# A change to a kernel

A Trainium2 kernel in raw Bass. Each change is traced through the code before it is run; then its result is given, and at the end why.

## The inputs

From the reference program:

~~~python
D_MODEL = 2048
BATCH = 1
SEQ = 512
DEPTH = 1
HEAD_DIM = 64
ATTN_HEADS = 16
ATTN_KV_HEADS = 4
ATTN_GROUP = ATTN_HEADS // ATTN_KV_HEADS
ATTN_WIDTH = ATTN_HEADS * HEAD_DIM
KV_WIDTH = ATTN_KV_HEADS * HEAD_DIM
WINDOW = 128
BLOCK = 128
RWKV_HEADS = 16
RWKV_HEAD_SIZE = 64
RWKV_WIDTH = RWKV_HEADS * RWKV_HEAD_SIZE
DECAY_RANK = 64
ICLR_RANK = 64
VRES_RANK = 32
GATE_RANK = 160
SHIFT_WIDTH = 3 * RWKV_WIDTH + DECAY_RANK + ICLR_RANK + GATE_RANK
FFN_HIDDEN = -(-8 * D_MODEL // (3 * 256)) * 256
IN_SPLITS = (ATTN_WIDTH, KV_WIDTH, KV_WIDTH, SHIFT_WIDTH, D_MODEL, D_MODEL)
N_IN = sum(IN_SPLITS)
NORM_EPS = 1e-5
LNX_EPS = 64e-5
kernel_name = 'hybrid_swa_sink_alibi_rwkv7_gated_swiglu'
_drawn_inputs = setup_inputs
def setup_inputs(seed: int = 0) -> dict:
    key = jax.random.key(seed)
    ks = jax.random.split(key, 32)
    L, D, C = DEPTH, D_MODEL, RWKV_WIDTH
    def nrm(k, shape, scale):
        return jax.random.normal(k, shape, jnp.float32) * scale
    def uni(k, shape, lo, hi):
        return jax.random.uniform(k, shape, jnp.float32, lo, hi)
    return {
        'x': nrm(ks[0], (BATCH, SEQ, D), 1.0),
        'norm_mix': 1.0 + nrm(ks[1], (L, D), 0.02),
        'norm_ffn': 1.0 + nrm(ks[2], (L, D), 0.02),
        'norm_final': 1.0 + nrm(ks[3], (D,), 0.02),
        'w_in': nrm(ks[4], (L, D, N_IN), D ** -0.5),
        'attn_sinks': nrm(ks[5], (L, ATTN_HEADS), 0.5),
        'tshift_mix': uni(ks[6], (L, SHIFT_WIDTH), 0.0, 1.0),
        'decay_up': nrm(ks[7], (L, DECAY_RANK, C), 0.1 * DECAY_RANK ** -0.5),
        'decay_bias': uni(ks[8], (L, C), -5.0, 1.0),
        'iclr_up': nrm(ks[9], (L, ICLR_RANK, C), 0.1 * ICLR_RANK ** -0.5),
        'iclr_bias': nrm(ks[10], (L, C), 0.1),
        'gate_up': nrm(ks[11], (L, GATE_RANK, C), GATE_RANK ** -0.5),
        'k_k': 0.85 + nrm(ks[12], (L, C), 0.05),
        'k_a': 1.0 + nrm(ks[13], (L, C), 0.05),
        'r_k': nrm(ks[14], (L, RWKV_HEADS, RWKV_HEAD_SIZE), 0.1),
        'lnx_w': 1.0 + nrm(ks[15], (L, C), 0.02),
        'lnx_b': nrm(ks[16], (L, C), 0.02),
        'vres_down': nrm(ks[17], (L - 1, D, VRES_RANK), D ** -0.5),
        'vres_mix': uni(ks[18], (L - 1, VRES_RANK), 0.0, 1.0),
        'vres_up': nrm(ks[19], (L - 1, VRES_RANK, C), VRES_RANK ** -0.5),
        'vres_bias': 1.0 + nrm(ks[20], (L - 1, C), 0.1),
        'w_branch_attn': nrm(ks[21], (L, ATTN_WIDTH, D), ATTN_WIDTH ** -0.5),
        'w_branch_rwkv': nrm(ks[22], (L, C, D), C ** -0.5),
        'w_out': nrm(ks[23], (L, D, D), D ** -0.5),
        'ffn_gate': nrm(ks[24], (L, D, FFN_HIDDEN), D ** -0.5),
        'ffn_up': nrm(ks[25], (L, D, FFN_HIDDEN), D ** -0.5),
        'ffn_down': nrm(ks[26], (L, FFN_HIDDEN, D), FFN_HIDDEN ** -0.5),
    }
def setup_inputs(seed=0):
    import zlib
    import numpy as np
    out = dict(_drawn_inputs(seed))
    spreads = {}
    factors = {'norm_mix': 4.288,
     'norm_ffn': 13.488,
     'norm_final': 25.405,
     'attn_sinks': 154.244,
     'decay_up': 22.786,
     'iclr_up': 4.41,
     'iclr_bias': 4.307,
     'k_k': 45.403,
     'k_a': 3.442,
     'lnx_w': 64.0,
     'lnx_b': 64.0}
    for name, (base, spread) in spreads.items():
        noise = np.random.default_rng([zlib.crc32(name.encode()), seed]).standard_normal(out[name].shape)
        drawn = base * np.exp(spread * noise) if base else spread * noise
        out[name] = __import__('jax').numpy.asarray(drawn.astype(out[name].dtype))
    for name, factor in factors.items():
        out[name] = (out[name] * factor).astype(out[name].dtype)
    return out
~~~

## The kernel

This version passes the check below. Parts that the changes do not touch are left out, as marked.

~~~python
import math
from contextlib import ExitStack
import numpy as np
import concourse.bass as bass
from concourse import mybir
P = 128
D_MODEL, T_SEQ = 2048, 512
KD = D_MODEL // P
HEADS, HD = 16, 64
KV_HEADS = 4
GROUP = HEADS // KV_HEADS
WIDTH = HEADS * HD
KV_WIDTH = KV_HEADS * HD
PAIRS = WIDTH // P
BLOCK = 128
OPERAND_ALIGN = 1024
NB = T_SEQ // BLOCK
CHUNK = 64
LEVELS = 5
BASE = 8
BASE_LEVELS = 2
SOLVE_LEVELS = LEVELS - BASE_LEVELS
assert BASE == 2 << BASE_LEVELS
HALF = P // 2
LAMBDA = math.exp(-0.5)
DECAY_RANK, ICLR_RANK, GATE_RANK = 64, 64, 160
FFN_HIDDEN = -(-8 * D_MODEL // (3 * 256)) * 256
GROUPS_F = 4
FG = FFN_HIDDEN // P // GROUPS_F
NORM_EPS, LNX_EPS = 1e-5, 64e-5
POOL_OUT = 6
OUT_PARTS = ((6, 9), (0, 3), (9, 12), (3, 6), (12, 16))
assert sum(b - a for a, b in OUT_PARTS) == KD
HALF_T = T_SEQ // 2
SLOT = KD * P
DSLOT = FG * P
QUARTER = SLOT // 4
LOW_PIECES = 4
STAGES = KV_HEADS // 2
ATT_TILES = 2 + GROUP
LOW0 = STAGES * ATT_TILES
N_LOW = 3
RW0 = LOW0 + N_LOW
RW_TILES = 7
# ... lines 45 to 47 left out
FGRP = 2 * FG + KD
C_MUK, C_MUR, C_MUV, C_DB, C_IB, C_KK, C_KA, C_RK, C_LW, C_LB = range(10)
NCST = 10
UNITS = 2 * NB
VECTOR_LOW = 4
ATT_FILL = ({"first": 8, "scores": 4, "probs0": 4, "probs1": 4, "out": 10},
            {"first": 8, "scores": 2, "probs0": 2, "probs1": 2, "out": 4})
FILL_TILE0 = (ATT_TILES, LOW0, RW0)
for _g in range(STAGES):
    assert (NB * (sum(ATT_FILL[_g].values()) - ATT_FILL[_g]["first"]) + ATT_FILL[_g]["first"]
            == (FILL_TILE0[_g + 1] - FILL_TILE0[_g]) * KD)
FILL = {"prep": 4, "tok": 3, "gram": 2, "solve": 3, "base": 7, "level_a": 2, "level_b": 1, "join_a": 2, "join_b": 2,
# ... lines 60 to 64 left out
def index(i, per, off):
    return i * per + off, off % 2, i * (per // 2) + off // 2
def first_piece(s, q):
    return 2 * q + s + 1 if q < 2 else 5 + s
def ffn_index(g, i, off):
    off += FFN0
    return g * FGRP + i * 2 + off, off % 2, g * (FGRP // 2) + i + off // 2
class Arena:
    def __init__(self, nc, at):
        self.nc, self.at = nc, at
    def __call__(self, name, shape, dt=mybir.dt.float32):
        size = int(np.prod(shape)) * (1 if dt == mybir.dt.uint8 else 4)
        t = self.nc.alloc_sbuf_tensor_at(name, [P] + list(shape), dt, offset=self.at)
        self.at += -(-size // 32) * 32
        return t
def build_layer(nc, xT, w_slots, w_ups, w_gu, w_down, norms, pair_cst, low_mu,
                sinks, consts, scan_lq, level_masks, att_cst, out):
    f32, f32r, u8 = mybir.dt.float32, mybir.dt.float32r, mybir.dt.uint8
    ALU, ACT = mybir.AluOpType, mybir.ActivationFunctionType
    AX = mybir.AxisListType.X
    MUL, ADD, SUB = ALU.mult, ALU.add, ALU.subtract
    V, A, PE = nc.vector, nc.scalar, nc.tensor
    gates_dram = nc.dram_tensor("gates_dram", (4 * PAIRS, P, T_SEQ), f32, kind="Internal").ap()
    y_dram = nc.dram_tensor("y_dram", (2 * PAIRS, P, T_SEQ), f32, kind="Internal").ap()
    x2_dram = nc.dram_tensor("x2_dram", (KD, P, T_SEQ), f32, kind="Internal").ap()
# ... lines 90 to 93 left out
    keep = Arena(nc, -(-small.at // OPERAND_ALIGN) * OPERAND_ALIGN)
    raw = [keep(f"raw{s}", [SLOT]) for s in range(2)]
    whi = [keep(f"whi{s}", [SLOT], f32r) for s in range(2)]
    wlo = [keep(f"wlo{s}", [SLOT], f32r) for s in range(2)]
# ... lines 98 to 107 left out
    X = start("X", [KD, T_SEQ])
    sq = [start(f"sq{i}", [T_SEQ]) for i in range(5)]
    sqsum = start("sqsum", [T_SEQ])
    qkv = Arena(nc, front.at)
    qT = [qkv(f"qT{g}", [GROUP, T_SEQ]) for g in range(STAGES)]
    vtok = [qkv(f"vtok{g}", [NB, P]) for g in range(STAGES)]
    assert qkv.at <= start.at
    att = Arena(nc, start.at)
    kT = [att(f"kT{g}", [T_SEQ]) for g in range(STAGES)]
    vT = [att(f"vT{g}", [T_SEQ]) for g in range(STAGES)]
    pT = att("pT", [2, 2, T_SEQ])
# ... lines 119 to 147 left out
    Y = rw("Y", [2, NB, P])
# ... lines 149 to 155 left out
    S, SA = rw("S", [P]), rw("SA", [P])
# ... lines 157 to 185 left out
    assert ffn.at <= merged_end
    assert max(rw.at, att.at, early.at, late.at, fend.at) <= nc.sbuf_usable_end
    with ExitStack() as ctx:
        def sem(name):
            return ctx.enter_context(nc.semaphore(name))
        dense = [ctx.enter_context(nc.psum_tensor(f"dense{i}", [P, T_SEQ], f32)) for i in range(2)]
        R = [ctx.enter_context(nc.psum_tensor(f"work{i}", [P, T_SEQ], f32)) for i in range(6)]
        RX, RW, RP = (R[3], R[2]), R[4], (R[5], R[0])
        RL = (R[2], R[0])
        raw_loaded = [sem(f"raw_loaded{s}") for s in range(2)]
        hi_ready, lo_ready = sem("hi_ready"), sem("lo_ready")
        first_raw = [sem(f"first_raw{s}") for s in range(2)]
        first_hi, first_lo, warm = sem("first_hi"), sem("first_lo"), sem("warm")
        tile_done = sem("tile_done")
        evacuated = sem("evacuated")
        cst_loaded, att_loaded, rw_loaded = sem("cst_loaded"), sem("att_loaded"), sem("rw_loaded")
        norms_loaded = sem("norms_loaded")
        x_loaded = [sem(f"x_loaded{g}") for g in range(KD // 2)]
        sq_ready, ss_done = sem("sq_ready"), sem("ss_done")
        sq_used = sem("sq_used")
        ms_ready, rms_ready = sem("ms_ready"), sem("rms_ready")
        h_hi_ready, h_lo_ready = sem("h_hi_ready"), sem("h_lo_ready")
        low_ready, shifted = sem("low_ready"), sem("shifted")
        vt_done, vtok_ready = sem("vt_done"), sem("vtok_ready")
        scores_done, stats_ready, exp_done = sem("scores_done"), sem("stats_ready"), sem("exp_done")
        probs_ready, pt_done, pt_read = sem("probs_ready"), sem("pt_done"), sem("pt_read")
        pv_done, pv_read = sem("pv_done"), sem("pv_read")
        yatt_stored = sem("yatt_stored")
        ups_loaded = [sem(f"ups_loaded{s}") for s in range(2)]
        cp_ready, ups_done, up_read = sem("cp_ready"), sem("ups_done"), sem("up_read")
# ... lines 216 to 228 left out
        join_w_done, join_x_done, join_done = sem("join_w_done"), sem("join_x_done"), sem("join_done")
        join_w_read, join_x_read, join_read = sem("join_w_read"), sem("join_x_read"), sem("join_read")
        g_seen, join_seen = sem("g_seen"), sem("join_seen")
        spread_ready, spread_done, base_ready = (
            sem("spread_ready"), sem("spread_done"), sem("base_ready"))
        m1_done, rhs_ready, m2_done, u_ready = (
            sem("m1_done"), sem("rhs_ready"), sem("m2_done"), sem("u_ready"))
        m3_done, s_ready, sa_ready = sem("m3_done"), sem("s_ready"), sem("sa_ready")
        y_done, y_read = sem("y_done"), sem("y_read")
        var_done, var_read, var_root = sem("var_done"), sem("var_read"), sem("var_root")
        y_fin, y_stored = sem("y_fin"), sem("y_stored")
        gate_ready, gate_stored = sem("gate_ready"), [sem(f"gate_stored{s}") for s in range(2)]
        ystage_loaded = [sem(f"ystage_loaded{h}") for h in range(PAIRS)]
        yb_hi, attn_lo, rwkv_lo = sem("yb_hi"), sem("attn_lo"), sem("rwkv_lo")
        gin_loaded = [sem(f"gin_loaded{s}") for s in range(2)]
        attn_half, merge_read = sem("attn_half"), sem("merge_read")
        mrg_ready, m_hi_ready, m_lo_ready = sem("mrg_ready"), sem("m_hi_ready"), sem("m_lo_ready")
        xin_loaded = [sem(f"xin_loaded{s}") for s in range(2)]
        bank_read = sem("bank_read")
        x2_ready, x2sq_ready, x2_hi, x2_lo, acc_ready = (
            sem("x2_ready"), sem("x2sq_ready"), sem("x2_hi"), sem("x2_lo"), sem("acc_ready"))
        x2_stored = [sem(f"x2_stored{s}") for s in range(2)]
        ss2_done, ms2_ready, rms2_ready = sem("ss2_done"), sem("ms2_ready"), sem("rms2_ready")
        resid_loaded = sem("resid_loaded")
        gate_n_ready, silu_ready, hid_ready, g_hi_ready, g_lo_ready = (
# ... lines 254 to 265 left out
        def first_key(b):
            return 0 if b else BLOCK
        def g_bank(w):
            return ((R[3], R[4]), (R[5], R[0]))[w % 2][w // 2 % 2]
        def by_block(ap):
            return ap.rearrange("p (t n) -> p t n", t=NB)
        def of_head(bank, e):
            return bank[0:CHUNK, e * NB * CHUNK:(e + 1) * NB * CHUNK].rearrange(
                "p (t n) -> p t n", t=NB)
        def R_half(bank):
            return bank[:, 0:NB * HALF].rearrange("p (t n) -> p t n", t=NB)
        def second_halves(ap, level):
            dims = "p t" if len(ap.shape) == 3 else "p"
            split = ap.rearrange(f"{dims} (g two n) -> {dims} g two n", two=2, n=2 << level)
            return split[:, :, :, 1, :] if len(ap.shape) == 3 else split[:, :, 1, :]
        def wide(ap, n):
            return ap.unsqueeze(1).to_broadcast([P, n, ap.shape[-1]])
        def tile_of(buf, m):
            return buf[:, m, :] if isinstance(m, int) else buf[:, bass.ds(m, 1), :].rearrange(
                "p a n -> p (a n)")
        class Fill:
            def __init__(self, step, counts=FILL):
                self.pos, self.step, self.counts = 0, step, counts
            def __call__(self, place):
                for _ in range(self.counts[place]):
                    self.step(self.pos // KD, self.pos % KD)
                    self.pos += 1
        block = ctx.enter_context(nc.Block())
        @block.sync
        def _(sp):
            def load(ix, src=None, cols=SLOT):
                n, s, _ = ix
                src = w_slots[n] if src is None else src
                if not (isinstance(n, int) and n < 2):
                    sp.wait_ge(lo_ready, n - 1)
                sp.dma_start(raw[s][:, 0:cols], src).then_inc(raw_loaded[s], 16)
            sp.dma_start(norm_g[:], norms).then_inc(norms_loaded, 16)
            half = SLOT // 2
            for g in range(KD // 2):
                sp.dma_start(X[:, 2 * g:2 * g + 2, :],
                             xT[2 * g:2 * g + 2].rearrange("k p t -> p k t")).then_inc(x_loaded[g], 16)
                if g < 2:
                    sp.dma_start(raw[g][:, 0:half], w_slots[g][:, 0:half]).then_inc(first_raw[g], 16)
                if g in (3, 5):
                    s = (g - 3) // 2
                    sp.dma_start(raw[s][:, half:SLOT], w_slots[s][:, half:SLOT]).then_inc(raw_loaded[s], 16)
            sp.dma_start(cst[:], consts).then_inc(cst_loaded, 16)
            load(index(0, 2, 2))
            sp.dma_start(lowmu[:], low_mu).then_inc(att_loaded, 16)
            sp.dma_start(att_const[:], att_cst).then_inc(att_loaded, 16)
            sp.dma_start(sink[:], sinks).then_inc(att_loaded, 16)
            for n in range(3, RW0 + 2):
                load(index(0, 2, n))
            sp.wait_ge(pv_read, STAGES * NB)
# ... lines 320 to 325 left out
                sp.wait_ge(ups_done, p + 1)
                sp.dma_start(ups[u][:], w_ups[p]).then_inc(ups_loaded[u], 16)
                for j in range(RW_TILES):
                    load(index(0, 2 * RW_TILES, RW0 + 2 + p * RW_TILES + j))
                    if j == 0 and p:
                        sp.wait_ge(y_fin, p)
                        sp.dma_start(y_dram[p + PAIRS - 1], bonus[:]).then_inc(y_stored, 16)
            sp.wait_ge(y_stored, 16 * PAIRS)
            sp.wait_ge(y_done, PAIRS)
            for h in range(PAIRS):
                end = min(2 * h + 2, KD - 1)
                sp.dma_start(ystage[:, 2 * h:end, :], y_dram[2 * h:end].rearrange("k p t -> p k t")
                             ).then_inc(ystage_loaded[h], 16)
            for s in range(2):
                sp.wait_ge(gate_stored[s], 16 * (2 * PAIRS + 1))
            for m in range(2):
                sp.dma_start(gin[m][:], gates_dram[2 * m:2 * m + 2].rearrange("k p t -> p k t")
                             ).then_inc(gin_loaded[m], 16)
            with sp.Fori(1, KD // 2) as i:
                for u in range(2):
                    m = i * 2 + u
                    load(index(i, 2, MERGE0 + u))
                    sp.wait_ge(merge_read, m - 1)
                    sp.dma_start(gin[u][:], gates_dram[bass.ds(m * 2, 2)].rearrange("k p t -> p k t")
                                 ).then_inc(gin_loaded[u], 16)
# ... lines 351 to 353 left out
            for m in range(2):
                sp.dma_start(xin[m][:], xT[m]).then_inc(xin_loaded[m], 16)
            with sp.Fori(1, KD // 2) as i:
                for u in range(2):
                    m = i * 2 + u
                    load(index(i, 2, OUT0 + u))
                    sp.wait_ge(x2_ready, m - 1)
                    sp.dma_start(xin[u][:], xT[m]).then_inc(xin_loaded[u], 16)
            for s in range(2):
                load(ffn_index(0, 0, s), w_gu[s])
            for s in range(2):
                sp.wait_ge(x2_stored[s], 16 * (KD // 2 + 1))
            def load_down(g):
                with sp.Fori(0, KD // 2) as i:
                    for u in range(2):
                        load(ffn_index(g, i, 2 * FG + u), w_down[g * KD + i * 2 + u], DSLOT)
# ... lines 370 to 386 left out
            for h in range(2):
                for m0, m1 in OUT_PARTS:
                    if m1 <= POOL_OUT:
                        sp.wait_ge(pool_out, h * POOL_OUT + m1)
                    else:
                        sp.wait_ge(out_ready, h * (KD - POOL_OUT) + m1 - POOL_OUT)
                    sp.dma_start(out[m0:m1, :, time_half[h]].rearrange("k p t -> p k t"),
# ... lines 394 to 396 left out
        def _(pool):
            def low_part(ix, cols=SLOT):
                n, s, _ = ix
                pool.wait_ge(hi_ready, n + 1)
                piece = cols // LOW_PIECES
                for i in range(LOW_PIECES):
                    at = slice(i * piece, (i + 1) * piece)
                    done = nc.gpsimd.tensor_tensor(wlo[s][:, at], raw[s][:, at],
                                                   whi[s][:, at].bitcast(f32), SUB)
                done.then_inc(lo_ready, 1)
# ... lines 407 to 436 left out
        def _(act):
# ... lines 438 to 440 left out
            act.sem_inc(y_stored, 16)
            for s in range(2):
                act.sem_inc(gate_stored[s], 16)
                act.sem_inc(x2_stored[s], 16)
            def copy(dst, src, scale=1.0):
                return A.activation(dst, src, ACT.Copy, scale=scale)
            def split(ix, cols=SLOT):
                n, s, h = ix
                act.wait_ge(raw_loaded[s], h * 16 + 16)
                if not (isinstance(n, int) and n < 2):
                    act.wait_ge(tile_done, n - 1)
                copy(whi[s][:, 0:cols], raw[s][:, 0:cols]).then_inc(hi_ready, 1)
            act.wait_ge(warm, 1)
            copy(tmp1[:, 0:1], proj[:, 0:1])
            act.wait_ge(norms_loaded, 16)
            def hi_part(k):
                act.wait_ge(x_loaded[k // 2], 16)
                copy(H_hi[:, k, :], X[:, k, :], norm_g[:, 0, k:k + 1]).then_inc(h_hi_ready, 1)
            def square(k):
                if k >= 5:
                    act.wait_ge(sq_used, k - 4)
                A.activation(sq[k % 5][:], X[:, k, :], ACT.Square).then_inc(sq_ready, 1)
            def first_split(s, q):
                if q % 2 == 0:
                    act.wait_ge((first_raw, raw_loaded)[q // 2][s], 16)
                at = slice(q * QUARTER, (q + 1) * QUARTER)
                copy(whi[s][:, at], raw[s][:, at]).then_inc(first_hi if q < 3 else hi_ready, 1)
            for q in range(4):
                first_split(0, q)
                for k in range(4 * q, 4 * q + 4):
                    hi_part(k)
                if q < 2:
                    first_split(1, q)
            for q in (2, 3):
                first_split(1, q)
            for k in range(6):
                square(k)
            split(index(0, 2, 2))
            act.wait_ge(tile_done, 1)
            copy(kT[0][:], dense[0][:]).then_inc(evacuated, 1)
            for k in range(6, KD):
                square(k)
# ... lines 483 to 489 left out
            for g in range(STAGES):
                def next_tile(tile, k):
                    if k == KD - 1:
                        split(index(0, 2, FILL_TILE0[g] + tile + 2))
                fill = Fill(next_tile, ATT_FILL[g])
                def exps(d, e):
                    W = 2 * (g * NB + d) + e
                    act.wait_ge(stats_ready, W + 1)
                    for h in range(GROUP):
                        p_h = probs[W % 4][:, h, first_key(d):2 * BLOCK]
                        A.activation(p_h, p_h, ACT.Exp,
                                     bias=negmax[W % 4][:, h:h + 1],
                                     accum_out=rowsum[W % 4][:, h:h + 1])
                    A.activation(sinkexp[W % 4][:], sinkexp[W % 4][:], ACT.Exp).then_inc(exp_done, 1)
                def turned(d, e):
                    act.wait_ge(pt_done, 2 * (g * NB + d) + e + 5)
                    if d:
                        copy(pT[:, e, 0, :], R[5][:])
                    copy(pT[:, e, 1, :], R[0][:]).then_inc(pt_read, 1)
# ... lines 509 to 513 left out
                for d in range(NB):
                    D = g * NB + d
# ... lines 516 to 535 left out
            for i in range(PAIRS // 2):
                for u in range(2):
                    p = i * 2 + u
                    c = cp[u]
                    def front_tile(j):
                        split(index(i, 2 * RW_TILES, RW0 + u * RW_TILES + j + 2))
                    def gate_step(tile, k):
                        if k < KD - 1:
                            return
                        n, s, _ = index(i, 2 * RW_TILES, RW0 + u * RW_TILES + 3 + tile)
                        split(index(i, 2 * RW_TILES, RW0 + u * RW_TILES + 3 + tile + 2))
                        act.wait_ge(evacuated, n + 3)
                        A.activation(gout[tile % 2][:], gout[tile % 2][:], ACT.Sigmoid
                                     ).then_inc(gate_ready, 1)
                        act.wait_ge(gate_ready, p * 4 + tile + 1)
                        act.dma_start(gates_dram[p * 4 + tile], gout[tile % 2][:]
                                      ).then_inc(gate_stored[tile % 2], 16)
# ... lines 553 to 613 left out
                            fill("u")
                            fill("state")
                        fill("rhs")
                    fill("u")
                    fill("state")
                    act.wait_ge(y_done, p + 1)
                    copy(kkbuf[:], R[5][:])
                    A.activation(tmp1[:], R[5][:], ACT.Square).then_inc(y_read, 1)
                    fill("y")
                    if p == PAIRS - 1:
                        act.wait_ge(tile_done, MERGE0)
                        for k in range(VECTOR_LOW):
                            act.wait_ge(ystage_loaded[k // 2], 16)
                            copy(H_hi[:, k, :], ystage[:, k, :]).then_inc(yb_hi, 1)
                    act.wait_ge(var_read, p + 2)
                    A.activation(tmp2[:], tmp2[:], ACT.Sqrt).then_inc(var_root, 1)
            for k in range(VECTOR_LOW, KD - 1):
                act.wait_ge(ystage_loaded[k // 2], 16)
                copy(H_hi[:, k, :], ystage[:, k, :]).then_inc(yb_hi, 1)
            act.wait_ge(y_fin, PAIRS)
            copy(H_hi[:, KD - 1, :], bonus[:]).then_inc(yb_hi, 1)
            with act.Fori(0, KD // 2) as i:
                for u in range(2):
                    m = i * 2 + u
                    split(index(i, 2, MERGE0 + u + 2))
                    act.wait_ge(mrg_ready, m + 1)
                    copy(tile_of(M_hi, m), mrg[u][:]).then_inc(m_hi_ready, 1)
            with act.Fori(0, KD // 2) as i:
                for u in range(2):
                    m = i * 2 + u
# ... lines 644 to 651 left out
            def hidden(g, t, cols):
                for u in range(2):
                    if u == 1:
                        hn = g * FG + t
                        act.wait_ge(gate_n_ready, hn + 1)
                        A.activation(gate_s[:], gate_n[:], ACT.Silu).then_inc(silu_ready, 1)
                    split(ffn_index(g, t, u + 2), cols)
                    if u == 1:
                        act.wait_ge(hid_ready, hn + 1)
                        copy(tile_of(G_hi, t), hid[:]).then_inc(g_hi_ready, 1)
            def last_square(m):
                act.wait_ge(fin_ready, m + 1)
                act.wait_ge(acc_ready, m + KD + 1)
                A.activation(fsq[:], tile_of(resid, m), ACT.Square).then_inc(fsq_ready, 1)
            def hidden_tiles(g):
                with act.Fori(0, FG - 1) as t:
                    hidden(g, t, SLOT)
                hidden(g, FG - 1, DSLOT)
# ... lines 670 to 689 left out
                act.wait_ge(tail_mean, h + 1)
                A.activation(tail_ms[h], tail_ms[h], ACT.Sqrt).then_inc(tail_root, 1)
                act.wait_ge(tail_spread, h + 1)
                copy(tail_scale[:, time_half[h]], R[1][:, time_half[h]]).then_inc(scale_copied, 1)
        @block.vector
        def _(dve):
            dve.sem_inc(var_read, 1)
            dve.sem_inc(bank_read, 2)
            dve.sem_inc(acc_ready, 1)
            def fence():
                V.drain()
            V.memset(proj[:, 0:1], 0.0).then_inc(warm, 1)
            dve.wait_ge(norms_loaded, 16)
            V.memset(sqsum[:], 0.0)
            def first_low(s, q):
                if q < 3:
                    dve.wait_ge(first_hi, first_piece(s, q))
                else:
                    dve.wait_ge(hi_ready, s + 1)
                at = slice(q * QUARTER, (q + 1) * QUARTER)
                V.tensor_tensor(wlo[s][:, at], raw[s][:, at], whi[s][:, at].bitcast(f32), SUB
                                ).then_inc(first_lo if q < 3 else lo_ready, 1)
            def add_square(k):
                dve.wait_ge(sq_ready, k + 1)
                fence()
                V.tensor_tensor(sqsum[:], sqsum[:], sq[k % 5][:], ADD).then_inc(sq_used, 1)
            for q in range(4):
                first_low(0, q)
# ... lines 718 to 727 left out
            dve.wait_ge(hi_ready, 3)
            V.tensor_tensor(wlo[0][:], raw[0][:], whi[0][:].bitcast(f32), SUB).then_inc(lo_ready, 1)
            for k in range(6, KD):
                add_square(k)
# ... lines 732 to 736 left out
            dve.wait_ge(evacuated, 4)
            V.tensor_tensor(kT[0][:], kT[0][:], rstd1[:], MUL)
            V.tensor_tensor(vT[0][:], vT[0][:], rstd1[:], MUL)
            def evacuate(dst, n, s):
                dve.wait_ge(tile_done, n + 1)
                V.tensor_tensor(dst, rstd1[:], dense[s][:], MUL).then_inc(evacuated, 1)
            def evacuate_qkv(g, j):
                n = g * ATT_TILES + j
                if j == 0:
                    evacuate(kT[g][:], n, n % 2)
                elif j == 1:
                    evacuate(vT[g][:], n, n % 2)
                else:
                    dve.wait_ge(tile_done, n + 1)
                    V.scalar_tensor_tensor(qT[g][:, j - 2, :], dense[n % 2][:], HD ** -0.5, rstd1[:],
                                           MUL, MUL).then_inc(evacuated, 1)
            def shift(dst, mu, scratch=tmp1):
                fence()
                cur, prev = proj[:, 1:T_SEQ + 1], proj[:, 0:T_SEQ]
                V.tensor_tensor(scratch[:], prev, cur, SUB)
                fence()
                V.scalar_tensor_tensor(dst, scratch[:], mu, cur, MUL, ADD).then_inc(shifted, 1)
# ... lines 759 to 761 left out
            for g in range(STAGES):
                def next_tile(tile, k):
                    if k < KD - 1:
                        return
                    if g + 1 < STAGES:
                        evacuate_qkv(g + 1, tile)
                    else:
                        evacuate(proj[:, 1:T_SEQ + 1], LOW0 + tile, tile % 2)
                        shift(low[tile][:], lowmu[:, tile:tile + 1])
                fill = Fill(next_tile, ATT_FILL[g])
                def stats(d, e):
                    D = g * NB + d
                    W = 2 * D + e
# ... lines 775 to 777 left out
                    dve.wait_ge(pt_done, W + 1)
                    k0 = first_key(d)
                    for h in range(GROUP):
                        V.scalar_tensor_tensor(
                            probs[s][:, h, k0:2 * BLOCK], dist[:, k0:2 * BLOCK],
                            slopes[:, head0 + h:head0 + h + 1],
                            R[1 + 2 * e + h // 2][:, (h % 2) * 2 * BLOCK + k0:(h % 2 + 1) * 2 * BLOCK],
                            MUL, ADD)
                    fence()
                    V.tensor_reduce(rowmax[s][:], probs[s][:, :, k0:2 * BLOCK], AX, ALU.max)
                    fence()
                    sinks_e = sink[:, head0:head0 + GROUP]
                    V.tensor_tensor(rowmax[s][:], rowmax[s][:], sinks_e, ALU.max)
                    fence()
                    V.tensor_scalar(negmax[s][:], rowmax[s][:], -1.0, None, MUL)
                    V.tensor_tensor(sinkexp[s][:], sinks_e, rowmax[s][:], SUB).then_inc(stats_ready, 1)
                def normalise(d, e):
                    W = 2 * (g * NB + d) + e
# ... lines 796 to 800 left out
                    fence()
                    k0 = first_key(d)
                    for h in range(GROUP):
                        p_h = probs[s][:, h, k0:2 * BLOCK]
                        last = V.tensor_scalar(p_h, p_h,
                                               rowinv[s][:, h:h + 1], None, MUL)
# ... lines 807 to 834 left out
            fence()
            V.tensor_reduce(block_of[:], same_block[:].rearrange("p (b i) -> p b i", i=BASE), AX, ALU.max)
            fence()
            V.tensor_copy(same_block[:].rearrange("p (b i) -> p b i", i=BASE),
                          block_of[:].unsqueeze(2).to_broadcast([P, P // BASE, BASE]))
            fence()
            for i in range(PAIRS // 2):
                for u in range(2):
# ... lines 843 to 847 left out
                    def gate_step(tile, k):
                        if k < KD - 1:
                            return
                        dve.wait_ge(gate_stored[tile % 2], (p * 2 + tile // 2) * 16 + 16)
                        evacuate(gout[tile % 2][:], n0 + 3 + tile, (s0 + 3 + tile) % 2)
# ... lines 853 to 883 left out
                    dve.wait_ge(kn_done, p + 1)
                    V.tensor_scalar(tmp1[:], R[3][:], 1e-24, None, ALU.max).then_inc(kn_read, 1)
                    fence()
                    V.tensor_tensor(q, by_block(rbuf[:]), by_block(a_in[:]), MUL)
# ... lines 888 to 985 left out
                    def attn_low(k):
                        dve.wait_ge(yb_hi, k + 1)
                        V.tensor_tensor(H_lo[:, k, :], ystage[:, k, :], H_hi[:, k, :].bitcast(f32), SUB
                                        ).then_inc(attn_lo, 1)
# ... lines 990 to 1004 left out
            for k in range(PAIRS, KD):
                dve.wait_ge(yb_hi, k + 1)
                V.tensor_tensor(H_lo[:, k, :], ystage[:, k, :] if k < KD - 1 else bonus[:],
                                H_hi[:, k, :].bitcast(f32), SUB).then_inc(rwkv_lo, 1)
            with dve.Fori(0, KD // 2) as i:
                for u in range(2):
                    m = i * 2 + u
                    a_bank, b_bank = (dense[1], dense[0]) if u == 0 else (R[0], R[1])
                    dve.wait_ge(gin_loaded[u], i * 16 + 16)
                    dve.wait_ge(attn_half, m + 1)
# ... lines 1015 to 1058 left out
            def down_tile(g, i, u):
                n, s, _ = ffn_index(g, i, 2 * FG + u)
                m = i * 2 + u
                dve.wait_ge(tile_done, n + 1)
                V.tensor_tensor(tile_of(resid, m), tile_of(resid, m), dense[s][:], ADD
                                ).then_inc(bank_read, 1)
# ... lines 1065 to 1073 left out
            def last_down(i, u):
                down_tile(GROUPS_F - 1, i, u)
                V.drain().then_inc(fin_ready, 1)
                dve.wait_ge(fsq_ready, i * 2 + u + 1)
                V.tensor_tensor(facc[:], facc[:], fsq[:], ADD).then_inc(acc_ready, 1)
# ... lines 1079 to 1082 left out
            def tail_down(h):
                dve.wait_ge(half_done, h + 1)
                part = resid[:, KD - 1, time_half[h]]
                V.tensor_tensor(part, part, last_bank[h][:, 0:HALF_T], ADD).then_inc(tail_fin, 1)
            def tail_average(h):
                dve.wait_ge(tail_ss, h + 1)
                V.tensor_scalar(tail_ms[h], R[2 + h][:, 0:2], 1.0 / D_MODEL, NORM_EPS, MUL, ADD
                                ).then_inc(tail_mean, 1)
            def tail_invert(h):
                dve.wait_ge(tail_root, h + 1)
                V.reciprocal(tail_ms[h], tail_ms[h]).then_inc(tail_inverse, 1)
            def scale_out(h, m0, m1):
                dve.wait_ge(tail_spread, h + 1)
                for m in range(m0, m1):
                    V.scalar_tensor_tensor(resid[:, m, time_half[h]], resid[:, m, time_half[h]],
                                           norm_g[:, 2, m:m + 1], R[4 + h][:, 0:HALF_T], MUL, MUL
                                           ).then_inc(out_ready, 1)
# ... lines 1100 to 1111 left out
        def _(pe):
            pe.sem_inc(pt_done, 4)
            pe.sem_inc(ups_done, 2)
            def steps(s, bank, ks, first, last, hi=H_hi, lo=H_lo, w0=0):
                for k in ks:
                    wk = slice((k - w0) * P, (k - w0 + 1) * P)
                    PE.matmul(bank[:], whi[s][:, wk], hi[:, k, :], start=(k == first), stop=False)
                    PE.matmul(bank[:], whi[s][:, wk], lo[:, k, :], start=False, stop=False)
                    done = PE.matmul(bank[:], wlo[s][:, wk], hi[:, k, :], start=False, stop=(k == last))
                return done
            def front_tile(ix):
                n, s, _ = ix
                pe.wait_ge(lo_ready, n + 1)
                pe.wait_ge(evacuated, n + 1)
                steps(s, dense[s], range(KD), 0, KD - 1).then_inc(tile_done, 1)
            def first_steps(s, q):
                if q < 3:
                    pe.wait_ge(first_lo, first_piece(s, q))
                else:
                    pe.wait_ge(lo_ready, s + 1)
                for k in range(4 * q, 4 * q + 4):
                    if s == 0:
                        pe.wait_ge(h_lo_ready, k + 1)
                    done = steps(s, dense[s], [k], 0, KD - 1)
                    if k == KD - 1:
                        done.then_inc(tile_done, 1)
            for q in range(4):
                first_steps(0, q)
                if q < 2:
                    first_steps(1, q)
            for q in (2, 3):
                first_steps(1, q)
            front_tile(index(0, 2, 2))
            pe.wait_ge(cst_loaded, 16)
            pe.wait_ge(sq_used, KD)
            PE.matmul(R[0][:], ones, sqsum[:], start=True, stop=True).then_inc(ss_done, 1)
            for n in range(3, ATT_TILES):
                front_tile(index(0, 2, n))
            for g in range(STAGES):
                def next_tile(tile, k):
                    n, s, _ = index(0, 2, FILL_TILE0[g] + tile)
                    if k == 0:
                        pe.wait_ge(lo_ready, n + 1)
                        pe.wait_ge(evacuated, n + 1)
                    done = steps(s, dense[s], [k], 0, KD - 1)
                    if k == KD - 1:
                        done.then_inc(tile_done, 1)
                fill = Fill(next_tile, ATT_FILL[g])
                def scores(d):
                    if g + d:
                        pe.wait_ge(stats_ready, 2 * (g * NB + d))
                    k0 = first_key(d)
                    for h in range(GROUP):
                        for e in range(2):
                            done = PE.matmul(
                                R[1 + 2 * e + h // 2][:, (h % 2) * 2 * BLOCK + k0:(h % 2 + 1) * 2 * BLOCK],
                                qT[g][heads[e], h, d * BLOCK:(d + 1) * BLOCK],
                                kT[g][heads[e], (d - 1) * BLOCK + k0:(d + 1) * BLOCK],
                                start=True, stop=True)
                    done.then_inc(scores_done, 1)
                def turn(d, e):
                    W = 2 * (g * NB + d) + e
                    pe.wait_ge(probs_ready, W + 1)
                    pe.wait_ge(pt_read, W + 1)
                    for half in range(0 if d else 1, 2):
                        bank = (R[5], R[0])[half]
                        for h in range(GROUP):
                            done = PE.transpose(bank[:, h * BLOCK:(h + 1) * BLOCK],
                                                probs[W % 4][:, h, half * BLOCK:(half + 1) * BLOCK],
                                                ident)
                    done.then_inc(pt_done, 1)
# ... lines 1183 to 1189 left out
                for d in range(NB):
                    D = g * NB + d
# ... lines 1192 to 1202 left out
                    pe.wait_ge(pt_read, 2 * D + 3)
                    seen = range(0 if d else 1, 2)
                    for half in seen:
                        for e in range(2):
# ... lines 1207 to 1210 left out
            for i in range(PAIRS // 2):
                for u in range(2):
                    p = i * 2 + u
                    def tile_ix(j):
                        return index(i, 2 * RW_TILES, RW0 + u * RW_TILES + j)
                    def gate_step(tile, k):
                        n, s, _ = tile_ix(3 + tile)
                        if k == 0:
                            pe.wait_ge(lo_ready, n + 1)
                            pe.wait_ge(evacuated, n + 1)
                        done = steps(s, dense[s], [k], 0, KD - 1)
                        if k == KD - 1:
                            done.then_inc(tile_done, 1)
# ... lines 1224 to 1243 left out
                    for bank, src in ((R[1], icl), (R[2], kap), (R[0], vbuf)):
                        if src is vbuf:
                            pe.wait_ge(shifted, p * 3 + N_LOW + 3)
                        for t in range(NB):
                            at = slice(t * P, (t + 1) * P)
                            if src is vbuf:
                                done = PE.matmul(bank[:, at], src[:, at], head_center,
                                                 start=True, stop=True)
                            else:
                                done = PE.transpose(bank[:, at], src[:, at], ident)
                        done.then_inc(tok_done, 1)
# ... lines 1255 to 1394 left out
            def merge_steps(u, half, ks):
                lo_done, flag = ((attn_lo, attn_half), (rwkv_lo, tile_done))[half]
                pe.wait_ge(lo_ready, MERGE0 + u + 1)
                for k in ks:
                    pe.wait_ge(lo_done, k + 1)
                    done = steps((MERGE0 + u) % 2, halves[u][half], [half * PAIRS + k],
                                 half * PAIRS, half * PAIRS + PAIRS - 1)
                    if k == PAIRS - 1:
                        done.then_inc(flag, 1)
# ... lines 1404 to 1418 left out
            def later_tile(ix, ks=KD, hi=H_hi, lo=H_lo):
                n, s, _ = ix
                pe.wait_ge(lo_ready, n + 1)
                pe.wait_ge(bank_read, n - OUT0 + 1)
                steps(s, dense[s], range(ks), 0, ks - 1, hi, lo).then_inc(tile_done, 1)
            def tile_as_ready(ix, ready, count, depth=KD, hi=H_hi, lo=H_lo):
                n, s, _ = ix
                pe.wait_ge(lo_ready, n + 1)
                pe.wait_ge(bank_read, n - OUT0 + 1)
                pe.wait_ge(ready, count - 1)
                steps(s, dense[s], range(depth - 1), 0, depth - 1, hi, lo)
                pe.wait_ge(ready, count)
                steps(s, dense[s], [depth - 1], 0, depth - 1, hi, lo).then_inc(tile_done, 1)
# ... lines 1432 to 1436 left out
            def down_tiles(g, pairs=KD // 2):
                tile_as_ready(ffn_index(g, 0, 2 * FG), g_lo_ready, g * FG + FG, FG, G_hi, G_lo)
                later_tile(ffn_index(g, 0, 2 * FG + 1), FG, G_hi, G_lo)
                with pe.Fori(1, pairs) as i:
                    for u in range(2):
                        later_tile(ffn_index(g, i, 2 * FG + u), FG, G_hi, G_lo)
# ... lines 1443 to 1459 left out
            last, s_last, _ = ffn_index(GROUPS_F - 1, KD // 2 - 1, 2 * FG + 1)
            def half_tile(h, k0, k1):
                bank, cols = last_bank[h][:, 0:HALF_T], time_half[h]
                for k in range(k0, k1):
                    wk = slice(k * P, (k + 1) * P)
                    PE.matmul(bank, whi[s_last][:, wk], G_hi[:, k, cols], start=(k == 0), stop=False)
                    PE.matmul(bank, whi[s_last][:, wk], G_lo[:, k, cols], start=False, stop=False)
                    done = PE.matmul(bank, wlo[s_last][:, wk], G_hi[:, k, cols], start=False,
                                     stop=(k == FG - 1))
                if k1 == FG:
                    done.then_inc(half_done, 1)
            def tail_sums(h):
                pe.wait_ge(acc_ready, KD + 1 + KD - 1)
                pe.wait_ge(tail_squared, h + 1)
                for b in range(2):
                    tok = slice(h * HALF_T + b * P, h * HALF_T + (b + 1) * P)
                    PE.matmul(R[2 + h][:, b:b + 1], facc[:, tok], ones[:, 0:1], start=True, stop=False)
                    done = PE.matmul(R[2 + h][:, b:b + 1], tail_sq[:, tok], ones[:, 0:1],
                                     start=False, stop=True)
                done.then_inc(tail_ss, 1)
            def tail_broadcast(h):
                pe.wait_ge(tail_inverse, h + 1)
                for bank, at in ((R[4 + h], 0), (R[1], h * HALF_T)):
                    for b in range(2):
                        done = PE.matmul(bank[:, at + b * P:at + (b + 1) * P],
                                         tail_ms[h][:, b:b + 1].to_broadcast([P, P]), ident,
                                         start=True, stop=True)
                done.then_inc(tail_spread, 1)
# ... lines 1488 to 1497 left out
def _tiles(w):
    k, n = w.shape
    return np.ascontiguousarray(w.reshape(k // P, P, n // P, P).transpose(2, 1, 0, 3)).reshape(n // P, P, k)
# ... lines 1501 to 1524 left out
def kernel(**inputs):
# ... lines 1526 to 1552 left out
    w_slots = np.concatenate([w_front, w_branch, _tiles(a["w_out"][0])], 0)
# ... lines 1554 to 1574 left out
    args = {n: nc.dram_tensor(n, v.shape, mybir.dt.from_np(v.dtype), kind="ExternalInput").ap()
            for n, v in arrays.items()}
    out = nc.dram_tensor("out", (KD, P, T_SEQ), mybir.dt.float32, kind="ExternalOutput").ap()
# ... lines 1578 to 1581 left out
~~~

## The check

Each version is built for the chip and then run in the instruction-level simulator with its race detector on. The run must end, and the outputs must be finite and agree with the reference within bounds. A version can fail by a data race, a semaphore race, a deadlock, NaN or inf, wrong values, a read of memory that it has not written, or a refusal by the build. The simulator fills memory that was never written with NaN and refuses most reads of bytes that still belong to an earlier tile. The race detector takes semaphore waits and drains, with what follows from them, as order. Queue order serves between TensorE's matmuls and transposes, except in the row-tile case below; on another engine it does not order a compute instruction's write after an earlier compute instruction's read, whatever the distance. It also counts as data races, when nothing orders them, two engines on one PSUM bank and 32-partition quadrant, reads included; two matmuls from different row tiles of one tiling mode into one bank and quadrant; and two Pool instructions in which different Q7 cores both read or both write the same 16 partitions, the cores being counted from each operand's start partition. A wait on an engine's compute instruction covers its earlier compute instructions. Most reads of SBUF or PSUM bytes last written under another tensor's name are refused, padding included.

## Change 1, to the kernel above

~~~diff
--- before.py
+++ after.py
@@ -196,11 +196,12 @@
         hi_ready, lo_ready = sem("hi_ready"), sem("lo_ready")
         first_raw = [sem(f"first_raw{s}") for s in range(2)]
         first_hi, first_lo, warm = sem("first_hi"), sem("first_lo"), sem("warm")
+        first_row, second_quarter, zeroed = sem("first_row"), sem("second_quarter"), sem("zeroed")
         tile_done = sem("tile_done")
         evacuated = sem("evacuated")
         cst_loaded, att_loaded, rw_loaded = sem("cst_loaded"), sem("att_loaded"), sem("rw_loaded")
         norms_loaded = sem("norms_loaded")
-        x_loaded = [sem(f"x_loaded{g}") for g in range(KD // 2)]
+        rows_loaded = [sem(f"rows_loaded{g}") for g in range(KD // 2)]
         sq_ready, ss_done = sem("sq_ready"), sem("ss_done")
         sq_used = sem("sq_used")
         ms_ready, rms_ready = sem("ms_ready"), sem("rms_ready")
@@ -238,7 +239,6 @@
         var_done, var_read, var_root = sem("var_done"), sem("var_read"), sem("var_root")
         y_fin, y_stored = sem("y_fin"), sem("y_stored")
         gate_ready, gate_stored = sem("gate_ready"), [sem(f"gate_stored{s}") for s in range(2)]
-        ystage_loaded = [sem(f"ystage_loaded{h}") for h in range(PAIRS)]
         yb_hi, attn_lo, rwkv_lo = sem("yb_hi"), sem("attn_lo"), sem("rwkv_lo")
         gin_loaded = [sem(f"gin_loaded{s}") for s in range(2)]
         attn_half, merge_read = sem("attn_half"), sem("merge_read")
@@ -301,10 +301,12 @@
                 sp.dma_start(raw[s][:, 0:cols], src).then_inc(raw_loaded[s], 16)
             sp.dma_start(norm_g[:], norms).then_inc(norms_loaded, 16)
             half = SLOT // 2
+            sp.dma_start(X[:, 0, :], xT[0]).then_inc(first_row, 16)
             for g in range(KD // 2):
-                sp.dma_start(X[:, 2 * g:2 * g + 2, :],
-                             xT[2 * g:2 * g + 2].rearrange("k p t -> p k t")).then_inc(x_loaded[g], 16)
-                if g < 2:
+                k0 = max(2 * g, 1)
+                sp.dma_start(X[:, k0:2 * g + 2, :],
+                             xT[k0:2 * g + 2].rearrange("k p t -> p k t")).then_inc(rows_loaded[g], 16)
+                if g == 1:
                     sp.dma_start(raw[g][:, 0:half], w_slots[g][:, 0:half]).then_inc(first_raw[g], 16)
                 if g in (3, 5):
                     s = (g - 3) // 2
@@ -335,7 +337,7 @@
             for h in range(PAIRS):
                 end = min(2 * h + 2, KD - 1)
                 sp.dma_start(ystage[:, 2 * h:end, :], y_dram[2 * h:end].rearrange("k p t -> p k t")
-                             ).then_inc(ystage_loaded[h], 16)
+                             ).then_inc(rows_loaded[h], 16)
             for s in range(2):
                 sp.wait_ge(gate_stored[s], 16 * (2 * PAIRS + 1))
             for m in range(2):
@@ -450,11 +452,17 @@
                 if not (isinstance(n, int) and n < 2):
                     act.wait_ge(tile_done, n - 1)
                 copy(whi[s][:, 0:cols], raw[s][:, 0:cols]).then_inc(hi_ready, 1)
+            act.dma_start(raw[0][:, 0:QUARTER], w_slots[0][:, 0:QUARTER]).then_inc(first_raw[0], 16)
+            act.dma_start(raw[0][:, QUARTER:2 * QUARTER], w_slots[0][:, QUARTER:2 * QUARTER]
+                          ).then_inc(second_quarter, 16)
             act.wait_ge(warm, 1)
             copy(tmp1[:, 0:1], proj[:, 0:1])
             act.wait_ge(norms_loaded, 16)
             def hi_part(k):
-                act.wait_ge(x_loaded[k // 2], 16)
+                if k == 0:
+                    act.wait_ge(first_row, 16)
+                else:
+                    act.wait_ge(rows_loaded[k // 2], 16)
                 copy(H_hi[:, k, :], X[:, k, :], norm_g[:, 0, k:k + 1]).then_inc(h_hi_ready, 1)
             def square(k):
                 if k >= 5:
@@ -463,6 +471,8 @@
             def first_split(s, q):
                 if q % 2 == 0:
                     act.wait_ge((first_raw, raw_loaded)[q // 2][s], 16)
+                elif (s, q) == (0, 1):
+                    act.wait_ge(second_quarter, 16)
                 at = slice(q * QUARTER, (q + 1) * QUARTER)
                 copy(whi[s][:, at], raw[s][:, at]).then_inc(first_hi if q < 3 else hi_ready, 1)
             for q in range(4):
@@ -623,12 +633,12 @@
                     if p == PAIRS - 1:
                         act.wait_ge(tile_done, MERGE0)
                         for k in range(VECTOR_LOW):
-                            act.wait_ge(ystage_loaded[k // 2], 16)
+                            act.wait_ge(rows_loaded[k // 2], 32)
                             copy(H_hi[:, k, :], ystage[:, k, :]).then_inc(yb_hi, 1)
                     act.wait_ge(var_read, p + 2)
                     A.activation(tmp2[:], tmp2[:], ACT.Sqrt).then_inc(var_root, 1)
             for k in range(VECTOR_LOW, KD - 1):
-                act.wait_ge(ystage_loaded[k // 2], 16)
+                act.wait_ge(rows_loaded[k // 2], 32)
                 copy(H_hi[:, k, :], ystage[:, k, :]).then_inc(yb_hi, 1)
             act.wait_ge(y_fin, PAIRS)
             copy(H_hi[:, KD - 1, :], bonus[:]).then_inc(yb_hi, 1)
@@ -699,8 +709,8 @@
             def fence():
                 V.drain()
             V.memset(proj[:, 0:1], 0.0).then_inc(warm, 1)
+            V.memset(sqsum[:], 0.0).then_inc(zeroed, 1)
             dve.wait_ge(norms_loaded, 16)
-            V.memset(sqsum[:], 0.0)
             def first_low(s, q):
                 if q < 3:
                     dve.wait_ge(first_hi, first_piece(s, q))
@@ -1135,6 +1145,9 @@
                     done = steps(s, dense[s], [k], 0, KD - 1)
                     if k == KD - 1:
                         done.then_inc(tile_done, 1)
+            pe.wait_ge(zeroed, 1)
+            for _ in range(4):
+                PE.matmul(R[1][:], sqsum[:, 0:P], sqsum[:], start=True, stop=True)
             for q in range(4):
                 first_steps(0, q)
                 if q < 2:
~~~

### Trace

1. The diff, hunk by hunk.
 - Semaphores `first_row`, `second_quarter` and `zeroed` are added. `x_loaded` becomes `rows_loaded`, 8 entries.
 - `ystage_loaded` is removed.
 - SP loads `X[:, 0, :]` alone, then `X[:, k0:2g+2, :]`. It loads only `raw[1]`'s first half, at `g == 1`.
 - SP's `ystage` loads increment `rows_loaded[h]`.
 - ACT issues two DMAs for `raw[0]` columns 0:512 and 512:1024. `hi_part(0)` waits on `first_row`, and the others on `rows_loaded[k // 2]`.
 - `first_split(0, 1)` waits on `second_quarter`.
 - Both ACT loops that read `ystage` wait for `rows_loaded[k // 2]` at 32.
 - DVE clears `sqsum` before the norms wait and increments `zeroed`.
 - PE waits on `zeroed` and issues four matmuls from `sqsum` into `R[1]`.

2. Row loads. At g=0, `k0 = max(0, 1) = 1`, so the DMA covers row 1. At g=1, k0=2 and rows 2 and 3 load. At g=7, rows 14 and 15 load. Row 0 has its own DMA. All 16 rows are written once, and source and destination shapes agree: [P, 512] for row 0, [P, 1, 512] for row 1. ACT waits `first_row` ≥ 16 for k=0, `rows_loaded[0]` ≥ 16 for k=1, and `rows_loaded[7]` ≥ 16 for k=14 and 15. Each wait matches the DMA that brings the row.

3. First weight slot. SLOT = 2048, QUARTER = 512, half = 1024. ACT's two DMAs fill 0:1024 of `raw[0]`, and SP at g=3 fills 1024:2048. `first_split(0, 0)` waits `first_raw[0]` ≥ 16, which has one DMA behind it. `first_split(0, 1)` has q % 2 == 1 and takes the new branch. `first_split(1, 1)` takes neither branch, but `first_split(1, 0)` had already waited for all of `raw[1]`'s first half. Does DVE read `raw[0]` quarter 1 before it lands? `first_low(0, 1)` waits `first_hi` ≥ 3, and the increments run (0,0), (1,0), (0,1). The third is the copy that followed the `second_quarter` wait, so the read is ordered. SP's reload of `raw[0]` for n=2 waits `lo_ready` ≥ 1, which comes after `first_low(0, 3)` and so after both quarters. Closed.

4. Can two increments meet one wait on `rows_loaded`? The X load brings 0→16 and the `ystage` load 16→32. ACT waits for 16 on each of the 8 entries in the `hi_part` loop. SP issues the `ystage` loads only after `sp.wait_ge(y_done, PAIRS)` and `y_stored`. The last `y_done` comes from PE, which needed `h_lo_ready` up to 16 for its first tile and hence ACT's copies of X. The first DMA's full count and its wait therefore precede the second DMA's issue. The Trainium skill's DMA page warns about two DMAs in flight sharing one semaphore; these two are never in flight together. For h=7 the load covers 14:15, and k=14 waits `rows_loaded[7]` ≥ 32. Counts agree.

5. DVE start. `V.memset(sqsum[:], 0.0).then_inc(zeroed, 1)` needs no norms. `warm` still follows the `proj` memset. `add_square` drains before its read, so the memset is visible to it.

6. PE's new matmuls. The stationary operand `sqsum[:, 0:P]` is [128, 128] fp32, the moving one is [128, 512] fp32, and the output `R[1]` is one 2 KiB bank. The existing `PE.matmul(R[0][:], ones, sqsum[:], ...)` shows the same dtype use. The read of `sqsum` follows the memset through `zeroed`. The next printed users of `R[1]` are PE's `scores` matmuls with `start=True`, so the bank has TensorE order, and DVE reads it only after their signal. Zero times zero is finite.

7. What orders the end of that read before the next write of `sqsum`? The next writer is `add_square(0)`: `V.tensor_tensor(sqsum[:], sqsum[:], sq[k % 5][:], ADD)`. It waits `sq_ready` ≥ 1 and drains DVE only. The new matmuls carry no `then_inc`, so their completion is visible only through a later PE increment. The first one is `tile_done` = 1, at k = 15 of `first_steps(0, 3)`.

8. Does `sq_ready` carry that order? ACT before `square(0)` waits on `warm`, `norms_loaded`, `first_row`, `rows_loaded`, `first_raw`, `second_quarter` and `raw_loaded`. None comes from PE. ACT's first wait on PE is in `split(index(0, 2, 2))`, `tile_done` ≥ 1, after `square(0)` to `square(5)`.

9. Could `add_square(0)` sit after DVE's `dve.wait_ge(hi_ready, 3)`, which does follow `tile_done` = 1? `square(5)` waits `sq_used` ≥ 1, and ACT reaches the third `hi_ready` only after it. With `add_square(0)` behind that DVE wait, the earlier kernel would have locked. The printed loop there also starts at k = 6. So `add_square(0)` to `add_square(5)` lie in the ten left-out DVE lines after `first_low(0, q)`.

10. Might those left-out lines wait on PE? They must also hold the writes of `H_lo`, the rest of `first_low` for slot 1 and the loop of six squares. The earlier kernel had no PE read of `sqsum` before the `sq_used` ≥ 16 one, so these squares had no need of a PE wait. The only PE count available is `tile_done`, and the printed evacuation of the first tile is ACT's. DVE's remaining waits before the squares are `first_hi`, `hi_ready` 1 and 2 and presumably `h_hi_ready`, all ACT signals. The direction from DVE to PE (`first_lo`, `h_lo_ready`) gives no order back.

11. Timing would usually let four early matmuls finish long before the first square. Between two engines the check takes only waits and drains as order, so distance in time does not close it. The pair is a PE read of `sqsum` and a DVE write of the same bytes with no path from one to the other.

12. Weighing. The DMA split, the reused `rows_loaded` counts and the `R[1]` bank all close. One fault remains: a write after a read on `sqsum` across PE and DVE, on every schedule as far as the printed waits show. Values would come out right, so the race detector would be what stops the run. The left-out DVE lines are the only room for doubt.

Verdict before the run: it fails with a data race (chance of passing: 7 in 100).

### Result

The version failed with a data race.

~~~text
RaceCondition: Single-core race (core 0)
WRITE(sqsum_74) without proper synchronization with prior op READ(sqsum_74) which is PE instruction #4, but this WRITE is only synchronized with PE instructions through #0.
Prior Instruction I-4966 :  PE Matmult out=[dt.float32@work1_set:[[512, 128], [1, 512]]] in=[dt.float32@sqsum_74_set:[[512, 128], [1, 512]], dt.float32@sqsum_74_set:[[512, 128], [1, 128]]] start_tensor_calc=True stop_tensor_calc=True tile_size=(128, 128) tile_position=(0, 0) 
Current Instruction I-2579 : DVE TensorTensor out=[dt.float32@sqsum_74_set:[[512, 128], [1, 512]]] in=[dt.float32@sqsum_74_set:[[512, 128], [1, 512]], dt.float32@sq0_69_set:[[512, 128], [1, 512]]] op=AluOpType.add  update:S[sq_used]++1
~~~

## Trying a fix

Step 7 found it. `WRITE(sqsum_74)` is `add_square(0)`, which reads `sq0_69`; the prior `READ(sqsum_74)` is PE instruction #4, a matmul into `work1`. DVE is synchronized with PE only through #0, so a completion count from the last early matmul is missing.

~~~diff
--- before.py
+++ after.py
@@ -198,4 +198,5 @@
         first_hi, first_lo, warm = sem("first_hi"), sem("first_lo"), sem("warm")
         first_row, second_quarter, zeroed = sem("first_row"), sem("second_quarter"), sem("zeroed")
+        zeros_read = sem("zeros_read")
         tile_done = sem("tile_done")
         evacuated = sem("evacuated")
@@ -721,4 +722,6 @@
                                 ).then_inc(first_lo if q < 3 else lo_ready, 1)
             def add_square(k):
+                if k == 0:
+                    dve.wait_ge(zeros_read, 1)
                 dve.wait_ge(sq_ready, k + 1)
                 fence()
@@ -1148,5 +1151,6 @@
             pe.wait_ge(zeroed, 1)
             for _ in range(4):
-                PE.matmul(R[1][:], sqsum[:, 0:P], sqsum[:], start=True, stop=True)
+                zeros = PE.matmul(R[1][:], sqsum[:, 0:P], sqsum[:], start=True, stop=True)
+            zeros.then_inc(zeros_read, 1)
             for q in range(4):
                 first_steps(0, q)
~~~

The last early matmul raises `zeros_read`, which covers the three before it, and `add_square(0)` waits for it before the first sum is written. No cycle arises: those matmuls need only `zeroed`, which DVE raises at its start. One semaphore is added where the change had removed eight and added three. The remaining risk is a second fault behind this one, in left-out lines or in the reused `rows_loaded` counts; the trace closes the latter. Chance of passing: 90 in 100.

The patched version passed the check.

The run confirms that one count from the last early matmul, waited for before the first add, closes the race; the patched version was not run on a chip. This cures the fault by adding just the missing order. It keeps the whole change and gives up only the freedom of `add_square(0)` to run beside those four matmuls. The DMA split and the `rows_loaded` counts passed with it, but no run tested them alone.

## Why change 1 failed

The check's rule decides: between two engines only waits and drains, with what follows from them, make order, and the drain in `fence()` does not cover PE. Before the change, the first PE read of `sqsum` followed all the squares through `pe.wait_ge(sq_used, KD)`.

The Trainium skill's overview calls unsynchronised access to the same memory a real hazard. Here the late party would be a read whose product in `R[1]` no printed line uses before `scores` overwrites the columns it needs with `start=True`, so the printed code points to sums that stay right.

The trace in hindsight. The forecast of the trace was right. Steps 7 and 8 decided it: the next writer of `sqsum`, and an ACT stream with no PE wait before `square(0)`. Steps 9 and 10 rested on the left-out DVE lines after `first_low(0, q)`, and step 10's "presumably `h_hi_ready`" was a guess. The result settles the doubt: no unseen wait there orders the first add after the early matmuls. The patched version keeps the DMA split, the `rows_loaded` counts at 16 and 32, and the matmuls into `R[1]`, so the closures in steps 2 to 4 and 6 stand in the simulator.

To carry over. When warm-up matmuls that signal nothing borrow a buffer, find the next writer of that buffer on another engine and check that it waits, directly or through others, for a PE increment on the last of those matmuls or on a later PE matmul, transpose or drain. A wait for the zeros orders only the start of the read.
